# A change to a kernel

A Trainium2 kernel in Tile for eight cores. Each change is traced through the code before it is run; then its result is given, and at the end why.

## The inputs

From the reference program:

~~~python
D_MODEL = 1024
BATCH = 1
SEQ = 1024
DEPTH = 1
GRID_W = 64
CTX_LEN = 256
CHUNK = 64
EPS = 1e-6
NEG_BIG = -1e30
ML_HEADS = 4
ML_QK = D_MODEL // 8
ML_V = D_MODEL // 4
GLA_HEADS = 4
GLA_QK = D_MODEL // 8
GLA_V = D_MODEL // 4
GLA_RANK = 16
GLA_TAU = 16.0
CONV_K = 3
N_GROUPS = 4
EXPERTS_PER_GROUP = 4
N_EXPERTS = N_GROUPS * EXPERTS_PER_GROUP
TOP_K = 2
D_EXPERT = D_MODEL // 2
MOE_BLOCK = 128
ML_QK_W = ML_HEADS * ML_QK
ML_V_W = ML_HEADS * ML_V
GLA_QK_W = GLA_HEADS * GLA_QK
GLA_V_W = GLA_HEADS * GLA_V
IN_SIZES = (ML_QK_W, ML_QK_W, ML_V_W, ML_V_W, 4 * ML_HEADS,
            GLA_QK_W, GLA_QK_W, GLA_V_W, GLA_V_W, 2 * GLA_RANK,
            D_MODEL, D_MODEL)
IN_WIDTH = sum(IN_SIZES)
kernel_name = 'hybrid_mlstm_gla_hmoe_dit'
_drawn_inputs = setup_float32
def setup_float32(seed: int = 0) -> dict:
    key = jax.random.key(0)
    ks = jax.random.split(key, 26)
    def nrm(k, shape, scale):
        return jax.random.normal(k, shape, jnp.float32) * scale
    L = DEPTH
    d = D_MODEL
    inv = d ** -0.5
    gate_offset = jnp.array([0.0, 3.0], jnp.float32)[None, None, :, None]
    return {
        'x': nrm(ks[0], (BATCH, SEQ, d), 1.0),
        'c': nrm(ks[1], (BATCH, d), 1.0),
        'ctx': nrm(ks[2], (BATCH, CTX_LEN, d), 1.0),
        'c_ctx': nrm(ks[3], (d,), 1.0),
        'w_mod': nrm(ks[4], (L, d, 6 * d), 0.5 * inv),
        'b_mod': nrm(ks[5], (L, 6 * d), 0.01),
        'g_norm1': 1.0 + nrm(ks[6], (L, d), 0.1),
        'w_in': nrm(ks[7], (L, d, IN_WIDTH), inv),
        'ml_conv': nrm(ks[8], (L, CONV_K, CONV_K, 2 * ML_QK_W), 1.0 / CONV_K),
        'ml_conv_b': nrm(ks[9], (L, 2 * ML_QK_W), 0.01),
        'b_mgate': (nrm(ks[10], (L, 2, 2, ML_HEADS), 0.1) + gate_offset).reshape(L, 4 * ML_HEADS),
        'ml_norm': 1.0 + nrm(ks[11], (L, ML_V_W), 0.1),
        'gla_w2': nrm(ks[12], (L, 2, GLA_RANK, GLA_QK_W), GLA_RANK ** -0.5),
        'gla_b2': nrm(ks[13], (L, 2, GLA_QK_W), 0.01),
        'gla_norm': 1.0 + nrm(ks[14], (L, GLA_V_W), 0.1),
        'w_proj_m': nrm(ks[15], (L, ML_V_W, d), ML_V_W ** -0.5),
        'w_proj_g': nrm(ks[16], (L, GLA_V_W, d), GLA_V_W ** -0.5),
        'w_out': nrm(ks[17], (L, d, d), inv),
        'g_norm2': 1.0 + nrm(ks[18], (L, d), 0.1),
        'w_grp': nrm(ks[19], (L, d, N_GROUPS), inv),
        'b_grp': nrm(ks[20], (L, N_GROUPS), 0.01),
        'w_rexp': nrm(ks[21], (L, d, N_EXPERTS), inv),
        'b_rexp': nrm(ks[22], (L, N_EXPERTS), 0.01),
        'w_up': nrm(ks[23], (L, N_EXPERTS, d, 2 * D_EXPERT), inv),
        'w_down': nrm(ks[24], (L, N_EXPERTS, D_EXPERT, d), D_EXPERT ** -0.5),
        'g_final': 1.0 + nrm(ks[25], (d,), 0.1),
    }
def setup_float32(seed=0):
    import zlib
    import numpy as np
    out = dict(_drawn_inputs(seed))
    spreads = {}
    factors = {'ctx': 4.483,
     'c_ctx': 6.714,
     'b_mod': 4.567,
     'ml_conv_b': 23.532,
     'ml_norm': 4.913,
     'gla_w2': 2.827,
     'gla_b2': 27.295,
     'gla_norm': 4.153,
     'b_grp': 36.402,
     'b_rexp': 33.886}
    for name, (base, spread) in spreads.items():
        noise = np.random.default_rng([zlib.crc32(name.encode()), seed]).standard_normal(out[name].shape)
        drawn = base * np.exp(spread * noise) if base else spread * noise
        out[name] = __import__('jax').numpy.asarray(drawn.astype(out[name].dtype))
    for name, factor in factors.items():
        out[name] = (out[name] * factor).astype(out[name].dtype)
    return out
def setup_inputs():
    return {k: jnp.asarray(v).astype(jnp.bfloat16) for k, v in setup_float32(0).items()}
~~~

## The kernel

This version passes the check below. Parts that the changes do not touch are left out, as marked.

~~~python
import math
import concourse.bass as bass
from concourse import mybir
from concourse.kernels.custom_comms.mesh import tile_mesh_allgather_device
from concourse.kernels.custom_comms.operand import DstId, remote_transfer
from concourse.libnrt import PhysicalAddress, get_dma_mask_from_physical, logical_to_physical_core_id
F32 = mybir.dt.float32
BF = mybir.dt.bfloat16
ACT = mybir.ActivationFunctionType
ALU = mybir.AluOpType
AX = mybir.AxisListType
ds = bass.ds
GROUPS = [list(range(8))]
EPS = 1e-6
QSCALE = 128.0 ** -0.5
# ... lines 16 to 30 left out
def kernel(tc, ins, outs):
    nc = tc.nc
    V, S, G, T, Y = nc.vector, nc.scalar, nc.gpsimd, nc.tensor, nc.sync
# ... lines 34 to 45 left out
    with ExitStack() as es:
# ... lines 47 to 55 left out
        def pb(shape, dt=F32):
            return psB.tile(shape, dt, name="pb")
# ... lines 58 to 109 left out
        def late_loads():
            S.copy(out=wpm[0:1, 0, 0:1], in_=vsb[0:1, 4, 0:1])
            Y.dma_start(out=wpm[:], in_=ins["w_proj_m"][0].rearrange("(k p) n -> p k n", p=128))
            Y.dma_start(out=wr[:, :, 0:4], in_=ins["w_grp"][0].rearrange("(k p) n -> p k n", p=128))
            Y.dma_start(out=wr[:, :, 4:20], in_=ins["w_rexp"][0].rearrange("(k p) n -> p k n", p=128))
            Y.dma_start(out=br[:, 0:4], in_=ins["b_grp"][0:1, :].to_broadcast([128, 4]))
            Y.dma_start(out=br[:, 4:20], in_=ins["b_rexp"][0:1, :].to_broadcast([128, 16]))
            Y.dma_start(out=g2b[:], in_=ins["g_norm2"][0:1, :].to_broadcast([128, 1024]))
            Y.dma_start(out=gfb[:], in_=ins["g_final"][:].unsqueeze(0).to_broadcast([128, 1024]))
            Y.dma_start(out=ydram[:, :].rearrange("(p c) (a d) -> p (c a) d", p=128, d=256), in_=zrow[:].unsqueeze(1).to_broadcast([128, 32, 256]))
# ... lines 120 to 124 left out
        V.tensor_copy(out=idb[:], in_=idf[:])
# ... lines 126 to 145 left out
        pcols = pb([128, 64], BF)
        T.transpose(pcols[:, 0:60], rows[:, :], idb[0:60, 0:60])
        cols = cst.tile([128, 64], F32, name="cols")
        V.tensor_copy(out=cols[:, 0:60], in_=pcols[:, 0:60])
        cth = cst.tile([128, 16], F32, name="cth")
        S.activation(out=cth[:], in_=cols[:, 0:16], func=ACT.Tanh, scale=0.5)
        V.scalar_tensor_tensor(out=cth[:], in0=cth[:], scalar=1.0, in1=cols[:, 0:16], op0=ALU.add, op1=ALU.mult)
        cs = cst.tile([128, 2, 8], BF, name="cs")
        V.tensor_scalar(out=cs[:].rearrange("p a b -> p (a b)"), in0=cth[:], scalar1=0.5, scalar2=None, op0=ALU.mult)
# ... lines 155 to 159 left out
        V.scalar_tensor_tensor(out=xn[:], in0=xo[:], scalar=1.0, in1=xo[:], op0=ALU.mult, op1=ALU.mult, accum_out=ss[:, 0:1])
        V.scalar_tensor_tensor(out=cn[:], in0=xc[:], scalar=1.0, in1=xc[:], op0=ALU.mult, op1=ALU.mult, accum_out=ss[0:32, 1:2])
# ... lines 162 to 168 left out
        V.tensor_copy(out=hsend[:, :, 0:128], in_=pt[:])
# ... lines 170 to 172 left out
        V.tensor_copy(out=hsend[:, :, 128:160], in_=pt[:])
        hT0 = early.tile([128, 8, 8, 160], BF, name="hT0")
        tile_mesh_allgather_device(tc, hT0[:].rearrange("p r k t -> p r (k t)"), hsend[:].rearrange("p k t -> p (k t)"), "R p f -> S p R f", replica_groups=GROUPS, stream="h")
        def mod_part(wm, nv):
            pm = pb([128, 2, 2])
# ... lines 178 to 184 left out
        V.tensor_tensor(out=mine1[:], in0=pm[:], in1=bc(cols[:, 24:26], 2), op=ALU.add)
# ... lines 186 to 199 left out
        V.tensor_copy(out=W[0:1, 0, 256:257], in_=hT0[0:1, 0, 0, 0:1])
# ... lines 201 to 215 left out
        def mod2():
            for p in range(2):
                pm = mod_part(wmod2[:, p, :, :], 1)
                V.tensor_tensor(out=mine2[:, p, :], in0=pm[:, :, 0], in1=cols[:, 26 + 2 * p:28 + 2 * p], op=ALU.add)
# ... lines 220 to 241 left out
        def load_proj():
            Y.dma_start(out=wpg, in_=ins["w_proj_g"][0].rearrange("(k p) n -> p k n", p=128))
            Y.dma_start(out=wout, in_=ins["w_out"][0].rearrange("(k p) n -> p k n", p=128))
# ... lines 245 to 254 left out
        def fin_send(c, y):
            pt = pb([128, 2, 128], BF)
# ... lines 257 to 279 left out
        def mlstm():
            ar = tc.sbuf_pool(name="arm", bufs=1)
            aw = tc.sbuf_pool(name="armw", bufs=3)
            with ar as ar, aw as aw:
# ... lines 284 to 291 left out
                dgs = ar.tile([128, 18, 128], BF, name="dgs")
                for i in range(18):
                    V.tensor_scalar(out=dgs[:, i, :], in0=idb[:], scalar1=cols[:, 32 + i:33 + i], scalar2=None, op0=ALU.mult)
# ... lines 295 to 327 left out
                qk = ar.tile([128, 2, 1280], BF, name="qk")
                for j in range(2):
                    for si, (s0, sn) in enumerate(SEG):
# ... lines 331 to 333 left out
                        if si == 0:
                            for dx in range(3):
                                T.matmul(pt[:, 0:256], lhsT=dgs[:, j * 9 + 3 + dx, :], rhs=qkc[:, dx:dx + 256], start=(dx == 0), stop=(dx == 2))
                        else:
                            r0 = 8 * (si - 1)
                            for dy in range(3):
                                for dx in range(3):
                                    i = dy * 3 + dx
                                    T.matmul(pt[:].rearrange("p (r c) -> p r c", c=64), lhsT=dgs[:, j * 9 + i, :], rhs=qkx[j][:, r0 + dy:r0 + dy + 8, dx:dx + 64], start=(i == 0), stop=(i == 8))
                        S.activation(out=qk[:, j, s0:s0 + sn], in_=pt[:, 0:sn], func=ACT.Silu, bias=cols[:, 30 + j:31 + j])
                def vo(c):
                    pt = proj_vo(c)
                    if c >= 2:
                        tg = aw.tile([128, 256], BF, name="tg")
                        S.activation(out=tg[:], in_=pt[:, 256:512], func=ACT.Tanh, scale=0.5)
                        V.scalar_tensor_tensor(out=gate[:, c - 2, :], in0=tg[:], scalar=1.0, in1=nrh[:], op0=ALU.add, op1=ALU.mult)
                rev = ar.tile([128, 128], F32, name="rev")
                G.affine_select(out=rev[:], in_=onesf[:], pattern=[[1, 128]], compare_op=ALU.is_equal, fill=0.0, base=-127, channel_multiplier=1)
                colt = {nm: ar.tile([128, 2, 10], F32, name="col" + nm) for nm in ("g", "wu", "enm")}
                cbk = ar.tile([128, 2, 10], F32, name="cbk")
                cm = ar.tile([128, 2, 10], F32, name="cm")
                def token_order(dst, src):
                    V.tensor_copy(out=dst[:, 0:2], in_=src[:, 0:2][:, ::-1])
                    V.tensor_copy(out=dst[:, 2:10], in_=src[:, 2:10][:, ::-1])
                def columns(row, fwd, bwd):
                    pt = pb([128, 10, 33])
                    for c in range(10):
                        T.transpose(pt[:, c, :], row[:, c * 128:(c + 1) * 128], idf[0:33, 0:33])
                    V.tensor_copy(out=fwd, in_=pt[:, :, 0])
                    V.tensor_copy(out=bwd, in_=pt[:, :, 32])
                columns(g, colt["g"][:, 0, :], cbk[:, 0, :])
                prv = pb([128, 10])
                T.matmul(prv[:], lhsT=rev[:], rhs=cbk[:, 0, :], start=True, stop=True)
                token_order(colt["g"][:, 1, :], prv)
                ends = ar.tile([128, 2, 10], F32, name="ends")
                prev = ar.tile([128, 2, 10], F32, name="prev")
                dec = ar.tile([128, 2, 10], F32, name="dec")
                pes = [pb([128, 10]) for _ in range(2)]
                for d in range(2):
                    T.matmul(pes[d][:], lhsT=onesf[32 * d:32 * d + 1, :], rhs=M[32 * d:32 * d + 1, 127:1280:128], start=True, stop=True)
                pts = []
                for d in range(2):
                    for s0, sn in SEG[1:]:
                        pt = (pa if d else pc)([128, 512])
                        T.matmul(pt[:], lhsT=onesf[32 * d:32 * d + 1, :], rhs=(M[0:1, s0:s0 + sn] if d == 0 else bview(M, s0, sn)), start=True, stop=True)
                        pts.append(pt)
                V.tensor_copy(out=ends[:, 0, :], in_=pes[0][:])
                token_order(ends[:, 1, :], pes[1])
                V.tensor_copy(out=prev[:, 0, 1:10], in_=ends[:, 0, 0:9])
                V.tensor_copy(out=prev[:, 0, 0:1], in_=ends[:, 0, 0:1])
                V.tensor_copy(out=prev[:, 1, 0:9], in_=ends[:, 1, 1:10])
                V.tensor_copy(out=prev[:, 1, 9:10], in_=ends[:, 1, 0:1])
                V.tensor_copy(out=prev[:, 1, 1:2], in_=ends[:, 1, 1:2])
                V.tensor_tensor(out=dec[:], in0=prev[:], in1=ends[:], op=ALU.subtract)
                zero = ar.tile([128, 1], F32, name="zero")
                S.activation(out=zero[:], in_=qk[:, 1, 1279:1280], func=ACT.Copy, scale=0.0)
                lnq = ar.tile([128, 1], F32, name="lnq")
                S.activation(out=lnq[:], in_=qk[:, 1, 1279:1280], func=ACT.Copy, scale=0.0, bias=math.log(QSCALE))
                V.tensor_tensor(out=colt["wu"][:], in0=colt["g"][:], in1=ends[:], op=ALU.subtract)
                S.activation(out=colt["wu"][:], in_=colt["wu"][:], func=ACT.Exp, bias=zero[:])
                vo(0)
                vo(1)
                D = ar.tile([128, 2, 8, 128], BF, name="D")
                wq = ar.tile([128, 2, 8, 128], BF, name="wq")
                for d in range(2):
                    for hf in range(2):
                        ps3 = pts[2 * d + hf][:].rearrange("p (c t) -> p c t", t=128)
                        aD = aw.tile([128, 4, 128], F32, name="aD")
                        V.tensor_tensor(out=aD[:], in0=bc(colt["g"][:, d, 2 + 4 * hf:6 + 4 * hf], 128), in1=ps3, op=ALU.subtract)
                        sg_ = 1 if d == 0 else -1
                        G.affine_select(out=aD[:], in_=aD[:], pattern=[[0, 4], [sg_, 128]], compare_op=ALU.is_ge, fill=NEG, base=0, channel_multiplier=-sg_)
                        aW = aw.tile([128, 4, 128], F32, name="aW")
                        V.tensor_tensor(out=aW[:], in0=bc(prev[:, d, 2 + 4 * hf:6 + 4 * hf], 128), in1=ps3, op=ALU.subtract)
                        S.activation(out=D[:, d, 4 * hf:4 * hf + 4, :], in_=aD[:], func=ACT.Exp, bias=zero[:])
                        S.activation(out=wq[:, d, 4 * hf:4 * hf + 4, :], in_=aW[:], func=ACT.Exp, bias=lnq[:])
                    if d == 0:
                        vo(2)
                        vo(9)
                S.activation(out=dec[:], in_=dec[:], func=ACT.Exp, bias=zero[:])
                columns(M, cm[:, 0, :], cbk[:, 0, :])
                columns(Fc, cm[:, 1, :], cbk[:, 1, :])
                V.tensor_tensor(out=cbk[:, 0, :], in0=cbk[:, 0, :], in1=cbk[:, 1, :], op=ALU.add)
                V.tensor_tensor(out=colt["enm"][:, 0, :], in0=cm[:, 0, :], in1=cm[:, 1, :], op=ALU.add)
                prv = pb([128, 10])
                T.matmul(prv[:], lhsT=rev[:], rhs=cbk[:, 0, :], start=True, stop=True)
                token_order(colt["enm"][:, 1, :], prv)
                V.tensor_scalar(out=colt["enm"][:], in0=colt["enm"][:], scalar1=-88.0, scalar2=None, op0=ALU.max)
                S.activation(out=colt["enm"][:], in_=colt["enm"][:], func=ACT.Exp, scale=-1.0, bias=zero[:])
                kw = ar.tile([128, 2, 10, 128], BF, name="kw")
                for (c0, cn) in ((0, 2), (2, 8)):
                    pt = pb([128, 8, 128], BF)
                    for c in range(cn):
                        T.transpose(pt[:, c, :], qk[:, 1, (c0 + c) * 128:(c0 + c + 1) * 128], idb[:])
                    for d in range(2):
                        V.tensor_tensor(out=kw[:, d, c0:c0 + cn, :], in0=pt[:, 0:cn, :], in1=bc(colt["wu"][:, d, c0:c0 + cn], 128), op=ALU.mult)
                vo(3)
                vo(8)
# ... lines 431 to 445 stand in the diff
                vorder = [0, 1, 2, 9, 3, 8, 4, 7, 5, 6]
                rd = ar.tile([128, 2, 8], F32, name="rd")
                def dens(cs):
                    den = pb([128, 2, 8])
                    for c in cs:
                        for d in range(2):
                            T.matmul(den[:, d, c:c + 1], lhsT=P[:, d, c, :], rhs=vsb[:, 2 + c, 256:257], start=True, stop=False)
                            T.matmul(den[:, d, c:c + 1], lhsT=qw[:, d, c, :], rhs=Cb[:, d, c, 256:257], start=False, stop=True)
                    sl = slice(cs[0], cs[1] + 1, cs[1] - cs[0])
                    V.scalar_tensor_tensor(out=rd[:, :, sl], in0=den[:, :, sl], scalar=-1.0, in1=colt["enm"][:, :, 2 + cs[0]:3 + cs[1]:cs[1] - cs[0]], op0=ALU.mult, op1=ALU.max)
                    V.tensor_tensor(out=rd[:, :, sl], in0=rd[:, :, sl], in1=den[:, :, sl], op=ALU.max)
                    V.reciprocal(out=rd[:, :, sl], in_=rd[:, :, sl])
                def stage_h(c):
                    hs = aw.tile([128, 256], F32, name="hs", bufs=4)
                    nm = pa([128, 2, 256])
                    for d in range(2):
                        T.matmul(nm[:, d, :], lhsT=P[:, d, c, :], rhs=vsb[:, 2 + c, 0:256], start=True, stop=False)
                        T.matmul(nm[:, d, :], lhsT=qw[:, d, c, :], rhs=Cb[:, d, c, 0:256], start=False, stop=True)
# ... lines 464 to 479 stand in the diff
                        T.matmul(pt[:], lhsT=kw[:, d, j, :], rhs=vsb[:, j, 0:257], start=True, stop=True)
                        if i == 0:
                            V.tensor_copy(out=Cs[:, d, :], in_=pt[:])
                        else:
# ... lines 484 to 489 stand in the diff
                            pipe.step(c, stage_h(c))
                pipe.flush()
        def gla():
            ar = tc.sbuf_pool(name="garm", bufs=1)
            aw = tc.sbuf_pool(name="garmw", bufs=3)
            with ar as ar, aw as aw:
                nrm = ar.tile([128, 256], BF, name="gnrm")
                Y.dma_start(out=nrm[:], in_=ins["gla_norm"][0:1, ds(hd * 256, 256)].to_broadcast([128, 256]))
                w2p = ar.tile([32, 2, 128], BF, name="w2p")
                G.memset(w2p[:], 0.0)
                for d in range(2):
                    Y.dma_start(out=w2p[16 * d:16 * d + 16, d, :], in_=ins["gla_w2"][0, d][:, ds(hd * 128, 128)])
                Y.dma_start(out=W[:, :, 800:1312], in_=win[:, :, ds(hd * 512 + 6192, 512)])
                lrT = ar.tile([32, 1280], BF, name="lrT")
                for si, (s0, sn) in enumerate(SEG):
                    pt = proj_T(lambda k: W[:, k, 768:800], si)
                    S.copy(out=lrT[:, s0:s0 + sn], in_=pt[0:32, 0:sn])
                nrh = ar.tile([128, 256], BF, name="nrh")
                V.tensor_scalar(out=nrh[:], in0=nrm[:], scalar1=0.5, scalar2=None, op0=ALU.mult)
                ob = ar.tile([128, 128], BF, name="ob")
                G.memset(ob[:], 1.0)
                bdm = ar.tile([128, 4, 32], BF, name="bdm")
                G.affine_select(out=bdm[:], in_=ob[:].rearrange("p (a b) -> p a b", b=32), pattern=[[-32, 4], [0, 32]], compare_op=ALU.is_ge, fill=0.0, base=0, channel_multiplier=1)
                G.affine_select(out=bdm[:], in_=bdm[:], pattern=[[32, 4], [0, 32]], compare_op=ALU.is_ge, fill=0.0, base=31, channel_multiplier=-1)
                msk = ar.tile([128, 2, 128], BF, name="msk")
                bflat = bdm[:].rearrange("p a b -> p (a b)")
                G.affine_select(out=msk[:, 0, :], in_=bflat, pattern=[[1, 128]], compare_op=ALU.is_ge, fill=0.0, base=0, channel_multiplier=-1)
                G.affine_select(out=msk[:, 1, :], in_=bflat, pattern=[[-1, 128]], compare_op=ALU.is_ge, fill=0.0, base=0, channel_multiplier=1)
                rmask = ar.tile([128, 2, 4, 128], BF, name="rmask")
                G.memset(rmask[:], 1.0)
                G.memset(rmask[:, 0, :, 0:1], 0.0)
                G.memset(rmask[:, 1, :, 127:128], 0.0)
                qt = ar.tile([128, 2, 8, 128], BF, name="qt")
                qh = ar.tile([128, 2, 8, 128], BF, name="qh")
                kh = ar.tile([128, 2, 8, 128], BF, name="kh")
                qo = ar.tile([128, 2, 8, 128], BF, name="qo")
                kk = ar.tile([128, 2, 3, 8, 128], BF, name="kk")
                G.memset(kk[:], 0.0)
                G.memset(qo[:], 0.0)
                kn = ar.tile([128, 2, 10, 128], BF, name="kn")
                dec = ar.tile([128, 2, 10], F32, name="gdec")
                b = ar.tile([128, 1280], F32, name="gb")
                qkf = qkp[:].rearrange("p a b -> p (a b)")
                qs = qkf[:, 0:1024].rearrange("p (c t) -> p c t", t=128)
                ks = qkf[:, 1024:2304].rearrange("p (c t) -> p c t", t=128)
                I16 = 1.0 / 16
                mns, abs_ = [], []
                for d in range(2):
                    mn = aw.tile([128, 1280], F32, name="mn", tag="f", bufs=4)
                    ab = aw.tile([128, 1280], F32, name="ab", tag="f", bufs=4)
                    mns.append(mn)
                    abs_.append(ab)
                    for (s0, sn) in SEG:
                        pt = pa([128, 512])
                        T.matmul(pt[:, 0:sn], lhsT=w2p[:, d, :], rhs=lrT[:, s0:s0 + sn], start=True, stop=True)
                        S.activation(out=ab[:, s0:s0 + sn], in_=pt[:, 0:sn], func=ACT.Abs, bias=cols[:, 50 + d:51 + d])
                        V.tensor_scalar(out=mn[:, s0:s0 + sn], in0=pt[:, 0:sn], scalar1=cols[:, 50 + d:51 + d], scalar2=0.0, op0=ALU.add, op1=ALU.min)
                    S.activation(out=ab[:], in_=ab[:], func=ACT.Exp, scale=-1.0)
                onec = ar.tile([128, 1], F32, name="onec")
                S.activation(out=onec[:], in_=abs_[1][:, 0:1], func=ACT.Copy, scale=0.0, bias=1.0)
                for d in range(2):
                    S.activation(out=abs_[d][:], in_=abs_[d][:], func=ACT.Ln, bias=onec[:])
                for si in (1, 2):
                    pt = proj_T(lambda k: W[:, k, 0:128], si)
                    S.activation(out=qs[:, 4 * si - 4:4 * si, :], in_=pt[:].rearrange("p (c t) -> p c t", t=128), func=ACT.Copy, scale=QSCALE)
                for si, (s0, sn) in enumerate(SEG):
                    pt = proj_T(lambda k: W[:, k, 128:256], si)
                    S.copy(out=ks[:, s0 // 128:(s0 + sn) // 128, :], in_=pt[:, 0:sn].rearrange("p (c t) -> p c t", t=128))
                for c in range(10):
                    pt = proj_vo(c)
                    if c == 4:
                        late_loads()
                    if c == 8:
                        mod2()
                    if c >= 2:
                        tg = aw.tile([128, 256], BF, name="gtg")
                        S.activation(out=tg[:], in_=pt[:, 256:512], func=ACT.Tanh, scale=0.5)
                        V.scalar_tensor_tensor(out=tg[:], in0=tg[:], scalar=1.0, in1=pt[:, 256:512], op0=ALU.add, op1=ALU.mult)
                        G.tensor_tensor(out=gate[:, c - 2, :], in0=tg[:], in1=nrh[:], op=ALU.mult)
                for d in range(2):
# ... lines 570 to 590 left out
                    for (c0, cn) in ((0, 2), (2, 8)):
                        pt = pb([128, 8, 128], BF)
# ... lines 593 to 628 left out
                def scores(c):
# ... lines 630 to 632 left out
                    so = pb([128, 128])
# ... lines 634 to 656 left out
                for i in range(9):
# ... lines 658 to 667 left out
                    if i < 4:
# ... lines 669 to 671 left out
                        if i == 3:
                            load_proj()
# ... lines 674 to 686 left out
        inc = cca.remote_dma_broadcast_einops(rcv[:], pay[:], remote_sem=cca.sems[0], rearrange="R P S F -> S P R F")
# ... lines 688 to 699 left out
        V.tensor_copy(out=wup[0:1, :, 0, :].rearrange("p g (s c) -> p g s c", s=2)[:, :, :, 0], in_=rcvm[0:1, 0, 0:8].rearrange("p (g s) -> p g s", s=2))
        wdn = post.tile([128, 4, 2, 1024], BF, name="wdn")
        V.tensor_copy(out=wdn[0:1, :, 0, 0], in_=rcvm[0:1, 0, 0:4])
# ... lines 703 to 711 left out
        HALF = [slice(n * 512, (n + 1) * 512) for n in range(2)]
        def transpose_half(src, dst, n):
            pt = pb([128, 4, 128], BF)
# ... lines 715 to 718 left out
        V.tensor_copy(out=ev2b[:], in_=ev2[:])
# ... lines 720 to 731 left out
        V.scalar_tensor_tensor(out=A2c[:], in0=ev2[:, 0:4, 2:4], scalar=1.0, in1=cols[:, 52:60].rearrange("p (r b) -> p r b", b=2), op0=ALU.add, op1=ALU.mult)
        wrA = post.tile([128, 8, 20], BF, name="wrA")
        V.tensor_tensor(out=wrA[:], in0=wr[:], in1=bc(A2c[:].rearrange("p r b -> p (r b)"), 20), op=ALU.mult)
# ... lines 735 to 777 left out
        plb = pb([128, 20])
# ... lines 779 to 781 left out
        V.tensor_tensor(out=lgb[:], in0=plb[:], in1=br[:], op=ALU.add)
# ... lines 783 to 788 left out
        V.tensor_tensor(out=st2[:, 2:3], in0=st2[:, 0:1], in1=st2[:, 1:2], op=ALU.add)
        V.tensor_scalar(out=st2[:, 2:3], in0=st2[:, 2:3], scalar1=1.0 / 1024, scalar2=EPS, op0=ALU.mult, op1=ALU.add)
# ... lines 791 to 798 left out
        plg = pb([128, 20])
# ... lines 800 to 802 left out
        V.scalar_tensor_tensor(out=lg[:], in0=plg[:], scalar=st2[:, 3:4], in1=lgb[:], op0=ALU.mult, op1=ALU.add)
# ... lines 804 to 808 left out
        V.tensor_reduce(out=gm, in_=lg[:, 0:4], axis=AX.X, op=ALU.max)
        V.tensor_scalar(out=eg, in0=lg[:, 0:4], scalar1=gm, scalar2=None, op0=ALU.subtract)
        ohg = rt[:, 8:12]
        V.scalar_tensor_tensor(out=ohg, in0=lg[:, 0:4], scalar=gm, in1=desc4[:, 0:4], op0=ALU.is_equal, op1=ALU.mult)
        S.activation(out=eg, in_=eg, func=ACT.Exp, accum_out=gs)
        V.tensor_reduce(out=rt[:, 2:3], in_=ohg, axis=AX.X, op=ALU.max)
        off = rt[:, 12:16]
        V.tensor_scalar(out=off, in0=ohg, scalar1=rt[:, 2:3], scalar2=NEG, op0=ALU.not_equal, op1=ALU.mult)
        le = rt[:, 16:32]
        V.tensor_tensor(out=le.rearrange("p (g e) -> p g e", e=4), in0=lg[:, 4:20].rearrange("p (g e) -> p g e", e=4), in1=bc(off, 4), op=ALU.add)
# ... lines 819 to 826 left out
        V.scalar_tensor_tensor(out=le2, in0=oh1, scalar=-2e30, in1=le, op0=ALU.mult, op1=ALU.add)
        V.tensor_reduce(out=m2, in_=le2, axis=AX.X, op=ALU.max)
        V.tensor_tensor(out=rt[:, 36:37], in0=m2, in1=m1, op=ALU.subtract)
        S.activation(out=rt[:, 37:38], in_=rt[:, 36:37], func=ACT.Exp)
        V.scalar_tensor_tensor(out=oh2, in0=le2, scalar=m2, in1=desc4[:], op0=ALU.is_equal, op1=ALU.mult)
        V.tensor_reduce(out=rt[:, 35:36], in_=oh2, axis=AX.X, op=ALU.max)
        V.scalar_tensor_tensor(out=rt[:, 38:39], in0=rt[:, 37:38], scalar=1.0, in1=gs, op0=ALU.add, op1=ALU.mult)
        V.reciprocal(out=rt[:, 39:40], in_=rt[:, 38:39])
        wts = rt[:, 96:112]
        V.tensor_scalar(out=oh2, in0=oh2, scalar1=rt[:, 35:36], scalar2=rt[:, 37:38], op0=ALU.is_equal, op1=ALU.mult)
        V.tensor_tensor(out=wts, in0=oh1, in1=oh2, op=ALU.add)
        V.tensor_scalar(out=wts16[:], in0=wts, scalar1=rt[:, 39:40], scalar2=None, op0=ALU.mult)
# ... lines 839 to 848 left out
        V.tensor_scalar(out=mkb[:].rearrange("p g c -> p c g"), in0=wsel, scalar1=0.0, scalar2=None, op0=ALU.is_gt)
        prk = pb([128, 36])
# ... lines 851 to 854 left out
        ptot = pb([128, 4])
# ... lines 856 to 858 left out
        V.tensor_reduce(out=wsum[:], in_=wsel, axis=AX.X, op=ALU.add)
        pre = post.tile([128, 4, 8], F32, name="pre")
        V.scalar_tensor_tensor(out=pre[:], in0=mkb[:], scalar=8192.0, in1=rank, op0=ALU.mult, op1=ALU.add)
# ... lines 862 to 864 left out
        V.tensor_reduce(out=pri[:], in_=pre[:].rearrange("p g c -> p c g"), axis=AX.X, op=ALU.max)
        nbt = post.tile([128, 4, 8], F32, name="nbt")
        V.tensor_copy(out=pre1, in_=pri[:])
        V.tensor_tensor(out=nbt[:], in0=bc(ptot[:], 8), in1=thr[:].unsqueeze(1).to_broadcast([128, 4, 8]), op=ALU.is_gt)
        slo = post.tile([128, 8], I32, name="slo")
        V.tensor_single_scalar(out=slo[:], in_=pri[:], scalar=127, op=ALU.bitwise_and)
        V.tensor_copy(out=slot, in_=slo[:])
# ... lines 872 to 878 left out
        V.tensor_tensor(out=stm[:], in0=mkb[:], in1=bc(cum[:, 0:32:8], 8), op=ALU.mult)
        V.tensor_tensor(out=qst, in0=pre1, in1=slot, op=ALU.subtract)
        V.tensor_reduce(out=bst, in_=stm[:].rearrange("p g c -> p c g"), axis=AX.X, op=ALU.add)
        for c in (2, 3):
            slot_oh(c)
        V.scalar_tensor_tensor(out=blk, in0=bst, scalar=128.0, in1=qst, op0=ALU.mult, op1=ALU.add)
        ohb = post.tile([128, 8, 4, NB], BF, name="ohb")
        slot_oh(4)
        V.tensor_tensor(out=ohb[:, :, 3, :], in0=iob128[:, 0:NB].unsqueeze(1).to_broadcast([128, 8, NB]), in1=bc(blk, NB), op=ALU.is_equal)
        S.activation(out=ohb[:, :, 0, :], in_=ohb[:, :, 3, :], func=ACT.Copy, scale=iop[:])
        slot_oh(5)
        V.tensor_tensor(out=ohb[:, :, 1, :], in0=ohb[:, :, 3, :], in1=bc(iob[:, 0:8], NB), op=ALU.mult)
        V.tensor_tensor(out=ohb[:, :, 2, :], in0=ohb[:, :, 3, :], in1=bc(wsum[:], NB), op=ALU.mult)
        plist = pb([128, 4, NB])
# ... lines 893 to 899 left out
        V.tensor_copy(out=lst[:, 0, :], in_=plist[:, 0, :])
        V.scalar_tensor_tensor(out=idx0[:], in0=plist[:, 1, :], scalar=128.0, in1=lst[:, 0, :], op0=ALU.mult, op1=ALU.add)
        keep_warm(9, ohb[:].rearrange("p c a b -> p (c a b)")[:, 0:128])
        V.scalar_tensor_tensor(out=lst[:, 1, :], in0=plist[:, 1, :], scalar=128.0, in1=lst[:, 0, :], op0=ALU.mult, op1=ALU.add)
        V.tensor_scalar(out=lst[:, 0, :], in0=plist[:, 3, :], scalar1=-4096.0, scalar2=4096.0, op0=ALU.mult, op1=ALU.add)
# ... lines 905 to 922 left out
        def blk_in(xg):
            xgT = wk.tile([128, 8, 128], BF, name="xgT")
            pt = pb([128, 8, 128], BF)
# ... lines 926 to 940 left out
        def blk_act(ac):
            pt2 = pb([128, 2, 128], BF)
# ... lines 943 to 1039 left out
~~~

## The check

Each version is built for the chip and then run in the instruction-level simulator with its race detector on. The run must end, and the outputs must be finite and agree with the reference within bounds. A version can fail by a data race, a semaphore race, a deadlock, NaN or inf, wrong values, a read of memory that it has not written, or a refusal by the build. The simulator fills memory that was never written with NaN and refuses most reads of bytes that still belong to an earlier tile. Tile gives a tile its slot at its first write; tiles of one tag take their slots in the order in which the code first writes them, while other ready work may be reordered; a deadlock over slots is found when the kernel is built.

## Change 1, to the kernel above

~~~diff
--- before.py
+++ after.py
@@ -431,15 +431,6 @@
                 qw = wq
                 for d in range(2):
                     V.tensor_tensor(out=qw[:, d, :, :], in0=qk[:, 0, 256:1280].rearrange("p (c t) -> p c t", t=128), in1=wq[:, d, :, :], op=ALU.mult)
-                P = dgs[:].rearrange("p a b -> p (a b)")[:, 0:2048].rearrange("p (d c t) -> p d c t", d=2, c=8)
-                for h_ in range(2):
-                    sp = pb([128, 4, 128])
-                    for i in range(4):
-                        c = 4 * h_ + i
-                        cs_ = slice((2 + c) * 128, (3 + c) * 128)
-                        T.matmul(sp[:, i, :], lhsT=qk[:, 1, cs_], rhs=qk[:, 0, cs_], start=True, stop=True)
-                    for d in range(2):
-                        V.scalar_tensor_tensor(out=P[:, d, 4 * h_:4 * h_ + 4, :], in0=sp[:], scalar=QSCALE, in1=D[:, d, 4 * h_:4 * h_ + 4, :], op0=ALU.mult, op1=ALU.mult)
                 Cb = ar.tile([128, 2, 8, 257], BF, name="Cb")
                 orders = [list(range(10)), [1, 0] + list(range(9, 1, -1))]
                 Cs = ar.tile([128, 2, 257], F32, name="Cs")
@@ -464,16 +455,18 @@
                     S.activation(out=hs[:], in_=nm[:, 0, :], func=ACT.Copy, scale=rd[:, 0, c:c + 1])
                     V.scalar_tensor_tensor(out=hs[:], in0=nm[:, 1, :], scalar=rd[:, 1, c:c + 1], in1=hs[:], op0=ALU.mult, op1=ALU.add)
                     return hs[:]
+                P = dgs[:].rearrange("p a b -> p (a b)")[:, 0:2048].rearrange("p (d c t) -> p d c t", d=2, c=8)
                 pipe = OutPipe(aw)
                 for i in range(9):
-                    if i < 2:
-                        vo(vorder[2 * i + 6])
-                        vo(vorder[2 * i + 7])
                     if i == 2:
-                        late_loads()
-                    if i == 3:
-                        mod2()
-                        load_proj()
+                        for h_ in range(2):
+                            sp = pb([128, 4, 128])
+                            for u in range(4):
+                                c = 4 * h_ + u
+                                cs_ = slice((2 + c) * 128, (3 + c) * 128)
+                                T.matmul(sp[:, u, :], lhsT=qk[:, 1, cs_], rhs=qk[:, 0, cs_], start=True, stop=True)
+                            for d in range(2):
+                                V.scalar_tensor_tensor(out=P[:, d, 4 * h_:4 * h_ + 4, :], in0=sp[:], scalar=QSCALE, in1=D[:, d, 4 * h_:4 * h_ + 4, :], op0=ALU.mult, op1=ALU.mult)
                     for d in range(2):
                         j, nx = orders[d][i], orders[d][i + 1]
                         pt = pc([128, 257])
@@ -484,6 +477,14 @@
                             V.scalar_tensor_tensor(out=Cs[:, d, :], in0=Cs[:, d, :], scalar=dec[:, d, j:j + 1], in1=pt[:], op0=ALU.mult, op1=ALU.add)
                         if nx >= 2:
                             (G.tensor_copy if d else S.copy)(out=Cb[:, d, nx - 2, :], in_=Cs[:, d, :])
+                    if 2 <= i < 4:
+                        vo(vorder[2 * i + 2])
+                        vo(vorder[2 * i + 3])
+                    if i == 2:
+                        late_loads()
+                    if i == 3:
+                        mod2()
+                        load_proj()
                     if i in READY:
                         dens(READY[i])
                         for c in READY[i]:
~~~

### Trace

1. The diff, hunk by hunk.
   - Hunk 1 removes the block that forms `P` (a view of `dgs`) from two `sp = pb([128, 4, 128])` tiles, with inputs `qk` and `D`.
   - Hunk 2 puts the line `P = dgs[:]...` after `stage_h`. It removes the `vo` calls at i = 0, 1 and the `late_loads`, `mod2`, `load_proj` calls from the head of the loop body. It puts the `sp`/`P` block at `i == 2`, with `u` as inner index.
   - Hunk 3 puts the `vo` calls after the state updates, for `2 <= i < 4`, with indices `2 * i + 2` and `2 * i + 3`. `late_loads` (i = 2), `mod2` and `load_proj` (i = 3) follow them.
   - No shape, tag, pool or semaphore is new.

2. Which chunks do the moved `vo` calls cover? `vorder = [0, 1, 2, 9, 3, 8, 4, 7, 5, 6]`. Before the loop stand `vo(0)`, `vo(1)`, `vo(2)`, `vo(9)`, `vo(3)`, `vo(8)`. The old indices at i = 0 were 6, 7 and at i = 1 were 8, 9. The new ones at i = 2 are 2·2+2 = 6 and 7, hence `vo(4)`, `vo(7)`. At i = 3 they are 8 and 9, hence `vo(5)`, `vo(6)`. All ten chunks are covered once.

3. Does the state matmul read `vsb[:, j, 0:257]` before the chunk is projected? `orders[0][i] = i`, and `orders[1] = [1, 0, 9, 8, 7, 6, 5, 4, 3, 2]`.
   - i = 0 reads 0 and 1; i = 1 reads 1 and 0; i = 2 reads 2 and 9; i = 3 reads 3 and 8. All are projected before the loop.
   - i = 4 reads 4 and 7, projected at the end of i = 2.
   - i = 5 reads 5 and 6, projected at the end of i = 3; i = 6 reads 6 and 5.
   - i = 8, the last trip, reads 8 and 3.

   So each read follows its write in code order by at least one whole trip, and Tile turns that order into a wait. The body of `proj_vo` is left out; that it fills `vsb[:, c]` shows in that `vo` is the only per-chunk producer called here and takes `pt` from it.

4. When are `P` and the last `vsb` chunks first read by `dens` and `stage_h`? `READY` is left out, but `Cb` bounds it. `Cb[:, 0, c]` is written where nx = c+2, at i = c+1. For d = 1, nx = 11-(i+1), so `Cb[:, 1, c]` is written at i = 8-c. The larger of c+1 and 8-c is smallest for c = 3 (4, 5) and c = 4 (5, 4), giving i = 5. A `READY` entry below 5 would have read unwritten `Cb` in the passing version too. So the first consumer is i = 5, after `P` (i = 2) and the last `vo` (end of i = 3). At i = 5 chunks 3 and 4 need `vsb` 5 and 6, which `vo(5)` and `vo(6)` produced at i = 3.

5. Names. `dens` and `stage_h` read `P` as a closure variable of `mlstm`; it is bound before `OutPipe(aw)` and before any call. The loop index `i` is not clobbered, since the moved block uses `for u in range(4)`. It does rebind `c` and `d`; the next statement is `for d in range(2)`, which rebinds `d`. `c` is next used under `for c in READY[i]`. The functions `vo(c)`, `stage_h(c)` take it as a parameter.

6. Are the inputs of `P` still intact at i = 2? `qk` is written only by the `Silu` activation of the convolution; `qw = wq` overwrites `wq`, not `qk` or `D`. `D` is written in the `aD` loop only. Each is its own tag in `ar` with `bufs=1`, so `Cb` and `Cs` cannot take their slots. `dgs` is last read by the convolution matmuls, far earlier, and the view needs 2048 of 18·128 = 2304 elements. The write-after-read on `dgs` stays in the same direction as before.

7. PSUM. `sp` is 4·128·4 = 2048 bytes, one bank. Each of its four matmuls is a closed group (`start=True, stop=True`) on separate columns, so a later start clearing the bank's bits harms no open sum, which agrees with the Trainium skill's page on PSUM: bits are cleared, data is not. The two `scalar_tensor_tensor` instructions take one PSUM input and one SBUF input, which is legal on VectorE.

8. Could the new order of `pb` and `pc` tiles deadlock? At i = 2 the order is `sp`, `sp`, then the two `pc` tiles, then the tiles of `vo`. Each `sp` is freed by two VectorE instructions that depend only on `sp`, `D` and old readers of `dgs`. Each `pc` tile is freed by one VectorE instruction on `Cs` and `dec`. The `vo` tile is freed by its readers, among them the `Tanh` activation. `mod2` takes `pb` tiles at i = 3 after both `sp` are consumed; `dens` starts at i = 5. None of these consumers needs a tile that is first written later, so no cycle arises.

9. `late_loads` begins with `S.copy(out=wpm[0:1, 0, 0:1], in_=vsb[0:1, 4, 0:1])`. With the `vo` calls moved to i = 2 this read is the tight one: chunk 4 must come first. In hunk 3 `vo(vorder[6])` = `vo(4)` stands above `if i == 2: late_loads()` in the same trip. Had `late_loads` stayed at the head of the body, chunk 4 would have been unwritten; it moved too.

10. `load_proj` fills `wpg` and `wout`, passed without `[:]`, so views of some tile whose lines are left out; they may cover `W`. At i = 3 it stands after `vo(5)` and `vo(6)`, the last projections, so any overwrite is ordered after their reads. `mod2` keeps its place between `late_loads` and `load_proj`, and all three still precede the first `pipe.step`, so their order among the DMAs is unchanged.

11. `tg` in `aw` has three slots; each is freed by the VectorE write to `gate`. The four calls are spread over two later trips. No engine operand changes type, and every access starts at partition 0, so no quadrant mismatch appears.

12. Weighing. No fault was found. The riskiest new access is `late_loads` reading `vsb[0:1, 4, 0:1]`, closed by `vo(vorder[2 * i + 2])` directly above it at i = 2; next is `vsb` 4 and 7 at i = 4, closed by the same calls. The remaining doubt lies in the unseen bodies of `proj_vo`, `OutPipe` and `READY`. The forecast is that the version passes.

Verdict before the run: it passes the check (chance of passing: 92 in 100).

### Result

The version passed the check.

## Why change 1 passed

A near version read memory that it had not written, or went out of bounds:

~~~text
concourse.bass_interp.WorkerFailure: Worker process crashed during simulation: 1 (exit code 1), 2 (exit code 1), 3 (exit code 1), 4 (exit code 1)
Worker 1 raised RuntimeError: Attempt to read data for sbuf tensor vsb_292 (id: 49) accessed memory that's partially uninitialized
(The other workers' errors are in this exception's `raised`, and on stderr.)
~~~

From that version to this one:

~~~diff
--- before.py
+++ after.py
@@ -462,8 +462,8 @@
                         for h_ in range(2):
                             sp = pb([128, 4, 128])
-                            for i in range(4):
-                                c = 4 * h_ + i
+                            for u in range(4):
+                                c = 4 * h_ + u
                                 cs_ = slice((2 + c) * 128, (3 + c) * 128)
-                                T.matmul(sp[:, i, :], lhsT=qk[:, 1, cs_], rhs=qk[:, 0, cs_], start=True, stop=True)
+                                T.matmul(sp[:, u, :], lhsT=qk[:, 1, cs_], rhs=qk[:, 0, cs_], start=True, stop=True)
                             for d in range(2):
                                 V.scalar_tensor_tensor(out=P[:, d, 4 * h_:4 * h_ + 4, :], in0=sp[:], scalar=QSCALE, in1=D[:, d, 4 * h_:4 * h_ + 4, :], op0=ALU.mult, op1=ALU.mult)
~~~

The deciding rule is Python's and stands in the code: a nested `for` that reuses a name rebinds it for the rest of the outer trip. The moved block now sits inside `for i in range(9)`, above `2 <= i < 4`, `vorder[2 * i + 2]`, `orders[d][i]` and `if i == 2:`. Here it counts with `for u in range(4)`, so trip 2 keeps i = 2: `vo(4)` and `vo(7)` run, then `late_loads()`. Trip 3 runs `vo(5)` and `vo(6)`. The state matmul first reads `vsb` 4 and 7 at i = 4.

The near version counted with `for i in range(4)`, which leaves i = 3 for the rest of trip 2. That trip takes `orders[d][3]` and calls `vo(5)` and `vo(6)`; trip 3 does the same again. `vo(4)` and `vo(7)` never run, and neither does this `late_loads()`. At i = 4 `rhs=vsb[:, j, 0:257]` has j = 4 and j = 7, chunks never projected. That fits the message's "partially uninitialized" `vsb_292`. The message does not name the reader; likely it is this matmul. In the kernel before the change the same `for i in range(4)` stood ahead of the outer loop, which set `i` afresh, so it was harmless there.

On a chip. No chip run of this version is shown, and a pass in the simulator leaves that open.

The trace in hindsight. The forecast was right; no step that the verdict rests on is false. Step 3's "by at least one whole trip" overstates i = 0: chunks 0 and 1 are written before the loop, with no trip in between, and that order is enough. Step 5 decided it: "is not clobbered, since the moved block uses `for u in range(4)`", which is exactly the line the near version lacks. Step 3 had already named the reads that fail without it, `vsb` 4 and 7 at i = 4. Recounted, the indices 6, 7 and 8, 9, the `Cb` bound of i = 5 and the 2048 bytes of `sp` hold. Step 3 inferred, without seeing the left-out body, that `proj_vo` fills `vsb`; the near version's message supports that. Step 10 on `load_proj` and step 12 on `OutPipe` and `READY` also leaned on unprinted lines; the pass settles those for the simulator only.

To carry over. When a block with its own loop is moved into another loop's body, check that it does not rebind the outer index, and run by hand the later lines of that trip that still use it.
